# A change to a kernel

A Trainium2 kernel in raw Bass. Each change is traced through the code before it is run; then its result is given, and at the end why.

## The inputs

From the reference program:

~~~python
D_MODEL = 1024
BATCH = 1
SEQ = 512
DEPTH = 1
DEC_BATCH = 8
DEC_SEQ = 1
PAST_LEN = 2048
PAGE_SIZE = 128
HEAD_DIM = 64
N_HEADS = D_MODEL // HEAD_DIM
N_KV = 4
HPG = N_HEADS // N_KV
CMP_STRIDE = 16
CMP_BLOCK = 2 * CMP_STRIDE
CMP_HIDDEN = HEAD_DIM
SEL_BLOCK = 64
N_SELECT = 16
WINDOW = 512
Q_BLOCK = 128
S5_WIDTH = D_MODEL // 2
S5_CH = 16
S5_GROUPS = S5_WIDTH // S5_CH
S5_STATE = 64
D_FF = 4 * D_MODEL
D_Q = N_HEADS * HEAD_DIM
D_KV = N_KV * HEAD_DIM
D_IN = D_Q + 6 * D_KV + 3 * N_HEADS + S5_WIDTH + 2 * D_MODEL
SPLITS = [D_Q, D_Q + 6 * D_KV, D_Q + 6 * D_KV + 3 * N_HEADS, D_Q + 6 * D_KV + 3 * N_HEADS + S5_WIDTH]
EPS = 1e-6
NEG = -1e30
FORCE = 1e4
WIN_CACHE = min(WINDOW, PAST_LEN)
N_PAGES = PAST_LEN // PAGE_SIZE
N_PHYS = DEC_BATCH * N_PAGES + max(1, (DEC_BATCH * N_PAGES) // 4)
kernel_name = 'nsa_s5_gated_hybrid_step'
~~~

The reference program's inputs, by name, type and shape:

~~~text
x_prompt: float32 [1, 512, 1024]
x_sample: float32 [8, 1, 1024]
cache_kv_cmp: float32 [160, 128, 2, 4, 64]
cache_kv_slc: float32 [160, 128, 2, 4, 64]
state_kv_win: float32 [8, 512, 2, 4, 64]
state_s5: float32 [8, 32, 64, 2]
page_table: int32 [8, 16]
norm_mix_pre: float32 [1024]
norm_mix_post: float32 [1024]
norm_mlp_pre: float32 [1024]
norm_mlp_post: float32 [1024]
w_in: float32 [1024, 5168]
cmp_pe_k: float32 [32, 64]
cmp_w1_k: float32 [32, 64, 64]
cmp_w2_k: float32 [64, 64]
cmp_pe_v: float32 [32, 64]
cmp_w1_v: float32 [32, 64, 64]
cmp_w2_v: float32 [64, 64]
s5_a_re: float32 [32, 64]
s5_a_im: float32 [32, 64]
s5_log_dt: float32 [32]
s5_b_re: float32 [32, 64, 16]
s5_b_im: float32 [32, 64, 16]
s5_c_re: float32 [32, 16, 64]
s5_c_im: float32 [32, 16, 64]
s5_d: float32 [512]
s5_w_glu: float32 [512, 512]
s5_b_glu: float32 [512]
w_branch_nsa: float32 [1024, 1024]
w_branch_s5: float32 [512, 1024]
w_out: float32 [1024, 1024]
w_mlp_up: float32 [1024, 4096]
w_mlp_down: float32 [4096, 1024]
~~~

## The kernel

This version passes the check below. Parts that the changes do not touch are left out, as marked.

~~~python
from contextlib import ExitStack
import numpy as np
import concourse.bass as bass
from concourse import mybir
ALU = mybir.AluOpType
ACT = mybir.ActivationFunctionType
AX = mybir.AxisListType.X
F32 = mybir.dt.float32
BF16 = mybir.dt.bfloat16
I32 = mybir.dt.int32
P = 128
D = 1024
KD = D // P
T = 512
TT = T // P
NB = 8
NT = T + NB
HALF = NT // 2
PAGE = 128
N_PAGES = 16
N_PHYS = 160
NG, HPG, DH = 4, 4, 64
NH = NG * HPG
KVW = 2 * NG * DH
STRIDE = 16
NCH = N_PAGES * PAGE // STRIDE
NC = NCH - 1
NCP = T // STRIDE - 1
SELB = 64
NSEL = 33
TOPK = 16
WIN = 512
G5, N5, C5 = 32, 64, 16
NST = G5 // 2
FF = 4096
KF = FF // P
EPS = 1e-6
NEG = -1e30
FORCE = 1e4
C_KV = 1024
C_GN = C_KV + 3 * KVW
C_U = C_GN + 3 * NH
C_GM = C_U + 512
TWO_PI = 2.0 * np.pi
RND = 12582912.0
SLOT = 4096
NS = 3
CO_ID = 0
CO_MASK = CO_ID + P
CO_CMASK = CO_MASK + P
CO_ROWV = CO_CMASK + TT * NCP
CO_HSUM = CO_ROWV + TT
CO_HSUMT = CO_HSUM + 32
CO_BM = CO_HSUMT + P
CO_BMT = CO_BM + NB
CO_HM = CO_BMT + P
CO_ROW = CO_HM + NH
CO_GM16 = CO_ROW + 2
CO_PG = CO_GM16 + 4 * NB
CO_N = CO_PG + 4
# ... lines 61 to 81 left out
MLP_SEQ = [("up", 0), ("up", 1), ("down", 0), ("up", 2), ("down", 1), ("up", 3), ("down", 2), ("down", 3)]
SU = [(kind, 0, x) for x in range(4) for kind in ("ga", "gb", "na", "s5")] + [("out", 0, x) for x in range(4)]
W_OUT, W_UP = 16, 20
SU += [(kind, c, x) for kind, c in MLP_SEQ for x in range(4)]
W_END = len(SU) - 4
# ... lines 87 to 105 left out
PLAN = stream_plan()
SLAB = {(k, a): n for n, (k, a, _, _) in enumerate(PLAN)}
def landed_counts(who):
    counts, total = [], [0] * NS
    for n, entry in enumerate(PLAN):
        total[n % NS] += 16 * entry[2 + who]
        counts.append(total[n % NS])
    return counts
LANDED = [landed_counts(0), landed_counts(1)]
# ... lines 115 to 133 left out
HEAD_UNITS, REST_UNITS = projection_units()
UNITS = HEAD_UNITS + REST_UNITS
N_UNITS_A = len(UNITS)
SLOT_AFTER = (4, 10, 13, 17, 19, 24, 27, 29, 32, 36, 39, 40, 41, 42, 44)
def output_order():
    at = {}
    for q in range(4):
        i = 4 * q
        at[i + 3] = [(i, 0), (i, 1), (i + 1, 0)]
        at[i + 4] = [(i + 1, 1), (i + 2, 0)]
        at[i + 5] = [(i + 2, 1), (i + 3, 0)]
        at[i + 6] = [(i + 3, 1)]
    return at
Y_AT = output_order()
N_SLOTS = NST + 3
KV_TILES = [(c, m) for c in range(3) for m in range(4)]
def build(nc, a):
    with ExitStack() as ctx:
        def sb(name, shape, dt=F32):
            return ctx.enter_context(nc.sbuf_tensor(name, shape, dt))
        def sem(name):
            return ctx.enter_context(nc.semaphore(name))
# ... lines 156 to 160 left out
        QO = sb("QO", [P, 2 * KD * NT])
        KVU = sb("KVU", [P, 12 * NT])
        kvs = sb("kvs", [NB, 3 * KVW])
        R = sb("R", [P, 17920])
# ... lines 165 to 173 left out
        def tiny(n):
            used[0] += n
            assert used[0] <= 1696
            return small[:, used[0] - n:used[0]]
# ... lines 178 to 200 left out
        PS = ctx.enter_context(nc.psum_tensor("PS", [P, 8, 512], F32))
# ... lines 202 to 291 left out
        os5_ready = sem("os5_ready")
        mix_ready = sem("mix_ready")
        sig_ready = sem("sig_ready")
        to_ready = sem("to_ready")
        tu_ready = sem("tu_ready")
        tm_ready = sem("tm_ready")
        gain_in = sem("gain_in")
        x2_in = sem("x2_in")
# ... lines 300 to 305 left out
        pr_copied = sem("pr_copied")
# ... lines 307 to 324 left out
        BBT = R[:, 0:4096].rearrange("p (r i c) -> p r i c", r=2, i=NST)
        CCT = R[:, 4096:8192].rearrange("p (r i c) -> p r i c", r=2, i=NST)
        BBP = R[:, 8192:12288].rearrange("p (r i c) -> p r i c", r=2, i=NST)
        CCP = R[:, 12288:16384].rearrange("p (r i c) -> p r i c", r=2, i=NST)
        TAB = R[:, 8192:16384].rearrange("p (s r i t) -> p s r i t", s=2, r=2, i=4)
        WK = R[:, 16384:16896]
        STS = QO[:, KD * NT:KD * NT + 256].rearrange("p (c r) -> p c r", r=2)
        STP = QO[0:NST, KD * NT + 256:KD * NT + 512].rearrange("p (c r) -> p c r", r=2)
# ... lines 333 to 340 left out
        UPB = [(WK[:, 160 + 32 * k:176 + 32 * k], WK[:, 176 + 32 * k:192 + 32 * k]) for k in range(5)]
        EXT = (PS[:, 6, :], QO[:, 1040:1552])
        BAS = KVU[:, 4 * NT:4 * NT + 2048].rearrange("p (r i t) -> p r i t", r=2, i=NST)
        BAK = R[:, 16896:17920].rearrange("p (r i t) -> p r i t", r=2, i=NST // 2)
# ... lines 345 to 347 left out
        BU_BANK = (4, 5, 7)
# ... lines 349 to 351 left out
        XT = QO[:, KD * NT:KD * NT + 4096].rearrange("p (s c) -> p s c", s=8)
        w1c = R[:, 0:4096].rearrange("p (k c) -> p k c", k=2)[:, :, 0:1024].rearrange("p k (s h) -> p k s h", s=8)
        w2 = R[:, 1024:1088]
        SH = R[:, 3680:4192]
        PRE = R[:, 4192:4704]
        GEL = R[:, 4704:5216]
# ... lines 358 to 360 left out
        ROWST = R[:, 9824:9824 + 6144].rearrange("p (w c) -> p w c", w=3)
        QP = R[:, 9824:10336].rearrange("p (q b c) -> p q b c", q=2, b=NB)
        SA = R[:, 11872:13921]
        SW = R[:, 13921:14434]
        SC = R[:, 14434:14563]
        IMP = R[0:32, 14564:14697]
        SSEL = R[0:32, 14700:14733]
        SELX = R[:, 14740:14773]
        GH = R[:, 14780:14828]
        CMPA = R[0:32, 14828:15917].rearrange("p (j i) -> p j i", j=NSEL)
        CMPB = R[0:32, 1536:2625].rearrange("p (j i) -> p j i", j=NSEL)
        TIE = R[0:32, 2625:3714].rearrange("p (j i) -> p j i", j=NSEL)
        PTA = R[:, 1536:4096].rearrange("p (g c) -> p g c", c=P)
        PTN = R[0:NB, 4096:4352].rearrange("p (r c) -> p r c", r=2)
        PTC = R[:, 4352:4480]
        PNB = R[:, 4480:4496].rearrange("p (r b) -> p r b", r=2)
        OD = R[:, 4496:5008].rearrange("p (x d) -> p x d", d=DH)
        OS = R[:, 5008:5136].rearrange("p (b d) -> p b d", d=DH)
        KCZ = R[:, 16672:16796].rearrange("p (q j n) -> p q j n", q=2, j=2)
        PP = R[:, 9824:11872].rearrange("p (s r c) -> p s r c", s=2, r=2)
        PTP = R[:, 11872:13920].rearrange("p (s k c) -> p s k c", s=2, k=2)
        VZ = R[:, 0:1024].rearrange("p (g h d) -> p g h d", g=NG, h=HPG)
        PTPC = [R[:, c:c + 512].rearrange("p (g c) -> p g c", g=NG) for c in (14784, 15296, 15808, 1024)]
        PCF = R[:, 5216:5216 + TT * NH * 32].rearrange("p (t h n) -> p t h n", t=TT, h=NH)
        PCP = PCF[:, :, :, 0:NCP]
        sgl = R[:, 0:4 * NT].rearrange("p (k t) -> p k t", t=NT)
        RES = [KVU[:, 2 * NT * j:2 * NT * j + 2 * NT].rearrange("p (s t) -> p s t", s=2) for j in range(4)]
        mT = R[:, 14 * NT:22 * NT].rearrange("p (k t) -> p k t", t=NT)
        zo = R[:, 0:8 * NT].rearrange("p (k t) -> p k t", t=NT)
        TO = R[:, 4160:7280].rearrange("p (i k t) -> p i k t", i=3, k=4)
        TU = R[:, 2080:3640].rearrange("p (i k t) -> p i k t", i=3, k=2)
# ... lines 392 to 396 left out
        F = R[:, 0:2 * KD * NT].rearrange("p (s k t) -> p s k t", s=2, k=KD)
        TF = R[:, 8320:11440].rearrange("p (i k t) -> p i k t", i=3, k=4)
        TH = R[:, 11440:14560].rearrange("p (i k t) -> p i k t", i=3, k=4)
        WSB = [R[:, 14560:16608], QO[:, 0:2048], QO[:, 5 * D:7 * D]]
        CXB = [[R[:, c:c + HALF] for c in (16608, 16868, 17128, 17388)],
               [QO[:, c:c + HALF] for c in (2048, 2308, 2568, 2828)],
               [R[:, c:c + HALF] for c in (4160, 4420, 4680, 4940)],
               [KVU[:, c:c + HALF] for c in (4160, 4420, 4680, 5760)]]
        def weight_sums(w):
            ws = WSB[0 if w % 2 == 0 else 1 if w < W_OUT else 2].rearrange("p (i k c) -> p i k c", i=4, k=4)
            return [ws[:, j, 0:2] if SU[w][0] == "s5" else ws[:, j] for j in range(4)]
        def unit_work(w):
            return CXB[0 if w % 2 == 0 else 1 if w < W_OUT else 2 if w < W_UP else 3]
        yacc = KVU[:, 0:KD * NT].rearrange("p (k t) -> p k t", t=NT)
        ytp = R[:, 0:TT * D].rearrange("p (t d) -> p t d", d=D)
        yts = R[0:NB, 8320:8320 + D]
        def unit_blocks(w):
            kind, c, x = SU[w]
            lo, hi = slice(0, HALF), slice(HALF, NT)
            if w < W_OUT:
                dst = RES[("ga", "gb", "na", "s5").index(kind)]
                return dst[:, 0, lo], dst[:, 0, hi], dst[:, 1, lo], dst[:, 1, hi]
            dst = zo if kind == "out" else F[:, c % 2] if kind == "up" else yacc
            return dst[:, 2 * x, lo], dst[:, 2 * x, hi], dst[:, 2 * x + 1, lo], dst[:, 2 * x + 1, hi]
        YT_AFTER = {W_OUT + 1: (0, (0, 1)), W_OUT + 2: (0, (2, 3)), W_OUT + 3: (0, (6, 7)),
                    W_END + 1: (1, (0, 1)), W_END + 2: (1, (2, 3)), W_END + 3: (1, (6, 7))}
        YT_INSIDE = {W_OUT + 3: (0, (4, 5)), W_END + 3: (1, (4, 5))}
        NONE = (0, ())
        YT_BASE = (W_OUT, W_END)
        def yt_tiles(table, w):
            g, tiles = table.get(w, NONE)
            return [(g, m) for m in tiles]
        BANK_USES = []
# ... lines 430 to 434 left out
        BANK_AT = {use: i for i, use in enumerate(BANK_USES)}
        def bank_of(*use):
            return PS[:, BANK_AT[use] % 8, :]
        def product_of(w, i):
            return bank_of("p", w, i)[:, 0:HALF]
        def unit_weights(w):
            kind, c, x = SU[w]
            if w < W_OUT:
                n = SLAB[("gate" if kind in ("ga", "gb") else "branch", (x,))]
                at, nk = {"ga": (0, 8), "gb": (2048, 8), "na": (0, 8), "s5": (2048, 4)}[kind]
                S, c0 = slab(n)[:, at:at + 256 * nk].rearrange("p (k c) -> p k c", k=nk), 0
            else:
                n, nk = SLAB[(kind, (x // 2,) if kind == "out" else (c, x // 2))], KD
                S, c0 = slab(n).rearrange("p (k c) -> p k c", k=KD), 2 * P * (x % 2)
            lo, hi = slice(0, nk // 2), slice(nk // 2, nk)
            return (n, S[:, lo, c0:c0 + P], S[:, hi, c0:c0 + P], S[:, lo, c0 + P:c0 + 2 * P],
                    S[:, hi, c0 + P:c0 + 2 * P])
        def adds_up(w):
            return SU[w][0] == "down" and SU[w][1] > 0
        def slab(n):
            return stream[:, n % NS, :]
        def slab_page(arg, x, keys):
            b = 2 * (x // 4) + arg[1] if keys else 4 * arg[1] + x // 4
            return b * N_PAGES + 4 * arg[0] + x % 4
        def wait_slab(eng, n):
            if PLAN[n][2]:
                eng.wait_ge(slab_in[n % NS], LANDED[0][n])
            if PLAN[n][3]:
                eng.wait_ge(rows_in[n % NS], LANDED[1][n])
        def pair(u):
            return PS[:, 2 * (u % 2):2 * (u % 2) + 2, :]
        def halves(ap):
            return ap.rearrange("p (h t) -> p h t", h=2)
        UA = N_UNITS_A
        U_GLU = UA
        CB = [NB] + list(range(NB))
        CW = [(0, NB, 0, kind) for kind in range(2)]
        CW += [(1 + b, b, half, kind) for b in range(NB) for half in range(2) for kind in range(2)]
        KR = [(q, 2 * jj + bh, p) for q in range(5) for bh in range(2) for p in range(2) for jj in range(4)]
        TASKS = [(t, p, h, r, 2 if t < 2 else 1) for t in range(TT) for p in range(2)
                 for h in range(0, HPG, 2 if t < 2 else 1) for r in range(2)]
        NTK = len(TASKS)
        R_SE, R_IMP, R_SEL, R_SA = 9, 14, 30, 73
        R_CS = [34 + 10 * t for t in range(TT)]
        R_CE = [r + 5 for r in R_CS]
        PT_BANK = (5, 6, 7, 5, 6, 7, 5, 6, 7, 5)
        V_STEPS = [(kind, bh, q) for bh in range(2) for kind, q in
                   [("own", 0), ("win", 0)] + [("page", q) for q in range(4)]]
        V_AT = {1 + 4 * i: step for i, step in enumerate(V_STEPS)}
        def softmaxes(n):
            nx = TASKS[n][4]
            return [(nx * j + x, x, j, 256 * x) for x in range(nx) for j in range(2)]
        def score_block(n, j, c0):
            t = TASKS[n][0]
            return PS[:, 2 * (n % 2) + j, c0:c0 + P * (t + 1)]
        def scale_probs(eng, n, i, x, j, c0):
            t, p, h, r, nx = TASKS[n]
            col = 3 * ((2 * p + j) * HPG + h + x) + 1 + r
            k = 4 * (n % 2) + i
            S = PP[:, n % 2, j, c0:c0 + P * (t + 1)]
            return eng.tensor_scalar(S, S, ainv[:, k:k + 1], gtm[:, t, col:col + 1], ALU.mult, ALU.mult)
        def blocks(n, ap, w):
            if TASKS[n][4] == 1:
                return ap[:, 0:w].unsqueeze(1)
            return ap.rearrange("p (x c) -> p x c", x=2)[:, :, 0:w]
        def out_block(n):
            t, p, h, r, nx = TASKS[n]
            return oT[:, 4 * p + h:4 * p + h + nx, P * t:P * t + P]
        block = ctx.enter_context(nc.Block())
        @block.sync
        def _(sp):
# ... lines 506 to 513 left out
            def small_loads():
                for dst, name in ((s5d, "s5_d"), (bglu, "s5_b_glu")):
                    sp.dma_start(dst[:, :], a[name].rearrange("(k p) -> p k", p=P),
                                 allow_slow_non_contiguous=True).then_inc(vec_in, 16)
                sp.dma_start(pages[:, :], a["page_table"].rearrange("b (o n) -> o (b n)", o=1).to_broadcast(
                    [P, NB * N_PAGES])).then_inc(pages_in, 16)
            def state_load():
                sp.wait_ge(xn_ready, TT + 1)
                sp.dma_start(st0, a["state_s5"].rearrange("b (i g) n r -> (b i) (g n r)", g=2)).then_inc(h0_in, 16)
            wq = a["w_in"].rearrange("(k p) c -> p k c", p=P)
            slc = a["cache_kv_slc"].rearrange("n t k g d -> n t (k g d)")
            def compression_weights():
                sp.wait_ge(bu_full, 9)
                for k, kv in enumerate("kv"):
                    w1 = a[f"cmp_w1_{kv}"].rearrange("(f q s) (e i) h -> f q i (s e) h", f=2, q=4, e=2)
                    pe_ = a[f"cmp_pe_{kv}"].rearrange("(f q s) (e i) -> q i f (s e)", f=2, q=4, e=2)
                    for q in range(4):
                        for f in range(2):
                            col = 64 * (f ^ k)
                            sp.dma_start(w1c[32 * q:32 * q + 32, k, :, col:col + 64], w1[f, q]).then_inc(w1_in, 16)
                            sp.dma_start(peT[32 * q:32 * q + 32, k, f], pe_[q, :, f],
                                         allow_slow_non_contiguous=True).then_inc(w1_in, 16)
                    sp.dma_start(w2[64 * k:64 * k + 64, :], a[f"cmp_w2_{kv}"]).then_inc(w1_in, 16)
            for n, (kind, arg, count, _) in enumerate(PLAN):
# ... lines 538 to 543 left out
                S = slab(n)
# ... lines 545 to 611 left out
        ROWS = [P] * TT + [NB]
        N_PAR = 3
        NORM_UNITS = [(t, half) for t in range(5) for half in range(2)]
        @block.gpsimd
        def _(pool):
            n_ch = [0]
            def link(ins):
                n_ch[0] += 1
                ins.then_inc(pool_ch, 1)
                pool.wait_ge(pool_ch, n_ch[0])
# ... lines 622 to 628 left out
            def extend(out_r, out_i, in_r, in_i, u_r, u_i, wk):
                nc.gpsimd.tensor_tensor(out_r, in_r, u_r, ALU.mult)
                link(nc.gpsimd.tensor_tensor(wk, in_i, u_i, ALU.mult))
                link(nc.gpsimd.tensor_tensor(out_r, out_r, wk, ALU.subtract))
                nc.gpsimd.tensor_tensor(out_i, in_r, u_i, ALU.mult)
                link(nc.gpsimd.tensor_tensor(wk, in_i, u_r, ALU.mult))
                link(nc.gpsimd.tensor_tensor(out_i, out_i, wk, ALU.add))
            def square(to, of):
                (vr, vi), (xr, xi) = to, of
                nc.gpsimd.tensor_tensor(tp0, xi, xi, ALU.mult)
                link(nc.gpsimd.tensor_tensor(tp1, xr, xi, ALU.mult))
                link(nc.gpsimd.tensor_tensor(vr, xr, xr, ALU.mult))
                nc.gpsimd.tensor_tensor(vr, vr, tp0, ALU.subtract)
                link(nc.gpsimd.tensor_tensor(vi, tp1, tp1, ALU.add))
            nc.gpsimd.memset(BAS[:, 0, :, 0:1], 1.0)
# ... lines 644 to 705 left out
            G = nc.gpsimd.tensor_tensor
# ... lines 707 to 727 left out
        def _(act):
            n_ch = [0]
            def link(ins):
                n_ch[0] += 1
                ins.then_inc(act_ch, 1)
                act.wait_ge(act_ch, n_ch[0])
            def root(c0, c1, rows):
                return nc.scalar.activation(ssq[0:rows, c0:c1], ssq[0:rows, c0:c1], ACT.Sqrt, scale=1.0 / D,
                                            bias=epsb[0:rows, :])
            def rms(src, junk_, ready):
                for t, r in enumerate(ROWS):
                    ready(t)
                    link(nc.scalar.activation(junk_[0:r, :], src[0:r, t, :], ACT.Square,
                                              accum_out=ssq[0:r, t:t + 1]))
                    root(t, t + 1, r).then_inc(root_ready, 1)
# ... lines 743 to 762 left out
            for u, unit in enumerate(UNITS):
# ... lines 764 to 766 left out
                if kind == "gemm" and unit[4][0] != "gn":
# ... lines 768 to 781 left out
                    else:
                        dst = zst[:, to[2] % 2, :]
                    ins = nc.scalar.activation(halves(dst), pr[:, :, 0:HALF], ACT.Copy, scale=scale)
                elif kind == "gemm":
                    nc.scalar.activation(gsT[:, 0:HALF], pr[0:3 * NH, 0, 0:HALF], ACT.Sigmoid)
                    nc.scalar.activation(gsT[:, HALF:T], pr[0:3 * NH, 1, 0:T - HALF], ACT.Sigmoid)
                    ins = nc.scalar.activation(gsTs[0:3 * NH, :], pr[0:3 * NH, 1, T - HALF:HALF], ACT.Sigmoid)
                elif kind == "tr":
                    c, m = unit[1:]
# ... lines 791 to 845 left out
            def xt_evac(r, w):
                act.wait_ge(xt_full, r + 1)
                if r >= 8:
                    act.wait_ge(xt_used, r - 7)
                bank = 6 + r % 2
                nc.scalar.activation(XT[:, r % 8, 0:w], PS[:, bank, 0:w], ACT.Copy).then_inc(xt_ready, 1)
            def gelu(k, b):
                w = 4 * (NC if b < NB else NCP)
                act.wait_ge(pre_ready, k + 1)
                if k:
                    act.wait_ge(l2_full, k)
                nc.scalar.activation(GEL[:, 0:w], PRE[:, 0:w], ACT.Gelu_apprx_tanh).then_inc(gelu_ready, 1)
# ... lines 858 to 921 left out
            for m in range(4):
                u = U_GLU + m
                act.wait_ge(pair_full, u + 1)
                nc.scalar.activation(halves(sgl[:, m, :]), pair(u)[:, :, 0:HALF], ACT.Sigmoid,
                                     bias=bglu[:, m:m + 1]).then_inc(pair_free, 1)
            def gates(w):
                if 0 <= w < W_OUT and SU[w][0] in ("ga", "gb"):
                    act.wait_ge(pr_added, 5 * w + 5)
                    act.wait_ge(sum_ready, w + 1)
                    g = RES[("ga", "gb").index(SU[w][0])]
                    nc.scalar.activation(g, g, ACT.Sigmoid).then_inc(sig_ready, 1)
            def row_squares(tiles):
                for g, m in tiles:
                    done = KD * g + m
                    act.wait_ge(yg_ready, done + 1)
                    if done:
                        act.wait_ge(yt_sq, done)
                    for t in range(TT):
                        nc.scalar.activation(sqj[:, t, :], bank_of("t", g, m)[:, P * t:P * t + P], ACT.Square,
                                             accum_out=sqm[:, t, m:m + 1])
                    nc.scalar.activation(sqj[0:NB, TT, :], bank_of("s", g, m)[0:NB, 0:P], ACT.Square,
                                         accum_out=sqm[0:NB, TT, m:m + 1]).then_inc(yt_sq, 1)
            for w in range(len(SU)):
# ... lines 945 to 951 left out
                gates(w - 1)
                if w == W_OUT:
                    act.wait_ge(pr_added, 5 * W_OUT)
                    act.wait_ge(sum_ready, W_OUT)
                    act.dma_start(x1[:, 0:TT, :], a["x_prompt"].rearrange("o (t p) d -> p (o t) d", p=P)
                                  ).then_inc(x2_in, 16)
# ... lines 958 to 979 left out
        def _(dve):
            n_ch = [0]
            def link(ins):
                n_ch[0] += 1
                ins.then_inc(dve_ch, 1)
                dve.wait_ge(dve_ch, n_ch[0])
            V = nc.vector
            V.memset(epsb, EPS).then_inc(eps_ready, 1)
            def pre_norm(first, src, dst, gains, roots, make=None):
                def evac(t):
                    for half in range(2):
                        v = first + 2 * t + half
                        w = ROWS[t]
                        dve.wait_ge(xnt_full, v + 1)
                        V.tensor_tensor(hT[:, 4 * half:4 * half + 4, P * t:P * t + w],
                                        PS[:, 4 + v % 4, 0:4 * w].rearrange("p (k c) -> p k c", k=4),
                                        gains[:, 4 * half:4 * half + 4].unsqueeze(2).to_broadcast([P, 4, w]),
                                        ALU.mult).then_inc(xnt_free, 1)
# ... lines 998 to 1019 left out
            link(V.tensor_scalar(s5t, ang, 1.0 / TWO_PI, None, ALU.mult))
            link(V.tensor_scalar(s5t, s5t, RND, RND, ALU.add, ALU.subtract))
            link(V.scalar_tensor_tensor(ang2, s5t, -6.28125, ang, ALU.mult, ALU.add))
            link(V.scalar_tensor_tensor(ang2, s5t, -(TWO_PI - 6.28125), ang2, ALU.mult, ALU.add))
# ... lines 1024 to 1042 left out
            link(V.tensor_tensor(s5t, s5u, aim, ALU.mult))
            link(V.tensor_tensor(coi, coi, s5t, ALU.subtract))
            link(V.tensor_tensor(coi, coi, den, ALU.mult))
            CR, CI = (x.unsqueeze(2).to_broadcast([P, NST, C5]) for x in (cor, coi))
# ... lines 1047 to 1051 left out
            dve.wait_ge(zero_ready, 1)
            for r, op in ((0, ALU.subtract), (1, ALU.add)):
                for ii in range(4):
                    for g in range(2):
# ... lines 1056 to 1059 left out
            def extend(out_r, out_i, in_r, in_i, u_r, u_i, shape):
                w0, w1 = (e[:, 0:shape[0] * shape[1]].rearrange("p (i t) -> p i t", i=shape[0]) for e in EXT)
                V.tensor_tensor(w0, in_i, u_i, ALU.mult)
                V.tensor_tensor(w1, in_i, u_r, ALU.mult)
                V.tensor_tensor(out_r, in_r, u_r, ALU.mult)
                link(V.tensor_tensor(out_i, in_r, u_i, ALU.mult))
                V.tensor_tensor(out_r, out_r, w0, ALU.subtract)
                link(V.tensor_tensor(out_i, out_i, w1, ALU.add))
            m = 2
# ... lines 1069 to 1088 left out
            def y_evac(q):
                dve.wait_ge(h_used, 4 * q + 4)
                V.scalar_tensor_tensor(uT[:, q, 0:T], uT[:, q, 0:T], s5d[:, q:q + 1], PS[:, 6, 0:T],
                                       ALU.mult, ALU.add).then_inc(y_free, 1)
            def sample_states():
                dve.wait_ge(pair_free, UNITS.index(("bus",)) + 1)
                w4 = [w[:, 0:P].rearrange("p (b i) -> p b i", b=NB) for w in W5[0:4]]
                AR, AI, NI = (x.unsqueeze(1).to_broadcast([P, NB, NST]) for x in (abr, abi, nabi))
# ... lines 1097 to 1117 left out
            for i in range(NST):
# ... lines 1119 to 1132 left out
                r = mag[:, i:i + 1].to_broadcast([P, T])
                link(V.tensor_tensor(xi, xi, t2, ALU.subtract))
                V.tensor_tensor_scan(xr, r, xr, 0.0, ALU.mult, ALU.add)
                link(V.tensor_tensor_scan(xi, r, xi, 0.0, ALU.mult, ALU.add))
# ... lines 1137 to 1139 left out
                link(V.tensor_tensor(t2, st, xi, ALU.mult))
                link(V.tensor_tensor(hr[:, 0:T], hr[:, 0:T], t2, ALU.subtract))
                V.tensor_tensor(hi[:, 0:T], st, xr, ALU.mult)
                link(V.tensor_tensor(t1, ct, xi, ALU.mult))
# ... lines 1144 to 1217 left out
            def compressed(t):
# ... lines 1219 to 1228 left out
                V.tensor_tensor(PCP[:, t], PCP[:, t], cmx.unsqueeze(2).to_broadcast([P, NH, NCP]),
                                ALU.subtract).then_inc(cs_max, 1)
                dve.wait_ge(cs_exp, t + 1)
                link(V.reduce_sum(csm, PCP[:, t], AX))
# ... lines 1233 to 1238 left out
            def selected(q):
                dve.wait_ge(s_full, q + 1)
                link(V.tensor_tensor(SA[:, 512 * q:512 * q + 512].rearrange("p (j t) -> p j t", t=SELB),
                                     PS[:, q, :].rearrange("p (j t) -> p j t", t=SELB),
                                     SELX[:, 8 * q:8 * q + 8].unsqueeze(2).to_broadcast([P, 8, SELB]), ALU.add))
                link(V.reduce_max(pmx[:, q:q + 1], SA[:, 512 * q:512 * q + 512 + (q == 3)], AX))
# ... lines 1245 to 1270 left out
            dve.wait_ge(selx_full, 1)
            V.tensor_scalar(SELX, PS[:, 5, 0:NSEL], 1.0, -NEG, ALU.subtract, ALU.mult).then_inc(selx_read, 1)
            dve.wait_ge(selx_read, 1)
            link(V.tensor_tensor(SA[:, 2048:2049], SC[:, NC:NC + 1], SELX[:, NSEL - 1:NSEL], ALU.add))
# ... lines 1275 to 1303 left out
            for n in range(NTK + 2):
                if n < NTK:
# ... lines 1306 to 1308 left out
                    S = PS[:, bank:bank + 2, :]
                    if nx == 2:
                        S = S.rearrange("p j (x c) -> p (j x) c", x=2)
                    D_ = S[:, :, P * t:P * t + P]
# ... lines 1313 to 1329 left out
                    if m >= 2:
                        dve.wait_ge(ao_full, m - 1)
                    V.tensor_copy(blocks(m, PTP[:, m % 2, 1, :], P * (t + 1)),
                                  blocks(m, PS[:, 6, :], P * (t + 1))).then_inc(at_d, 1)
            dve.wait_ge(slab_used, SLAB[("vpage", (3, 1))] + 1)
            for j in range(4):
                rows = slice(32 * j, 32 * j + NH)
                own = consts[rows, CO_GM16:CO_GM16 + 2 * NG].unsqueeze(2).to_broadcast([NH, 2 * NG, DH])
                ins = V.tensor_tensor(OD[rows], PS[rows, 4, :].rearrange("p (x d) -> p x d", d=DH), own, ALU.mult)
            ins.then_inc(od_ready, 1)
            dve.wait_ge(od_ready, 1)
            V.tensor_reduce(OS, OD.rearrange("p (b g) d -> p b d g", g=NG), AX, ALU.add).then_inc(ot_ready, 1)
            def weight_sum(w, i):
                n, A11, A12, A21, A22 = unit_weights(w)
                S1, S2, S3, S4 = weight_sums(w)
                if i == 0:
                    wait_slab(dve, n)
                    if w >= 2:
                        dve.wait_ge(pr_full, 7 * (w - 2) + 5)
                    link(V.tensor_tensor(S1, A21, A22, ALU.add))
                elif i == 1:
                    link(V.tensor_tensor(S2, S1, A11, ALU.subtract))
                elif i == 2:
                    V.tensor_tensor(S3, A11, A21, ALU.subtract)
                else:
                    V.tensor_tensor(S4, A12, S2, ALU.subtract).then_inc(ws_ready, 1)
            def token_sums(B, to, kh=4):
                B11, B12, B21, B22 = (B[:, k, t] for k in (slice(0, kh), slice(kh, 2 * kh))
                                      for t in (slice(0, HALF), slice(HALF, NT)))
                link(V.tensor_tensor(to[:, 0], B12, B11, ALU.subtract))
                link(V.tensor_tensor(to[:, 1], B22, to[:, 0], ALU.subtract))
                V.tensor_tensor(B12, B22, B12, ALU.subtract)
                return V.tensor_tensor(to[:, 2], B21, to[:, 1], ALU.subtract)
            def row_scales(which):
                dve.wait_ge(yt_sq, KD * which + KD)
                V.tensor_reduce(ssq[:, 0:TT], sqm[:, 0:TT, :], AX, ALU.add)
                V.tensor_reduce(ssq[0:NB, TT:5], sqm[0:NB, TT:5, :], AX, ALU.add).then_inc(ssq_ready, 1)
                dve.wait_ge(root_ready, 6 + 6 * which)
                V.reciprocal(rstd[:, 0:TT], ssq[:, 0:TT])
                link(V.reciprocal(rstd[0:NB, TT:5], ssq[0:NB, TT:5]))
            def add(t):
                r = ROWS[t]
                V.scalar_tensor_tensor(x1[0:r, t, :], ytm[0:r, t, :], rstd[0:r, t:t + 1], x1[0:r, t, :],
                                       ALU.mult, ALU.add).then_inc(x1_ready, 1)
            dve.wait_ge(ao_free, NTK // 2)
            token_sums(hT, TH).then_inc(th_ready, 1)
            for i in range(4):
                weight_sum(0, i)
            dve.wait_ge(pair_free, U_GLU + 4)
            for m in range(4):
                V.tensor_tensor(uT[:, m, :], uT[:, m, :], sgl[:, m, :], ALU.mult).then_inc(os5_ready, 1)
            dve.wait_ge(ot_full, 1)
            dve.wait_ge(s5_store, 32)
            for p in range(2):
                for j in range(2):
                    ins = V.tensor_copy(oT[64 * j:64 * j + 64, 4 * p:4 * p + 4, T:NT],
                                        PS[0:DH, 5, 0:2 * P].rearrange("p (b x) -> p x b", x=32)
                                        [:, 8 * p + 4 * j:8 * p + 4 * j + 4, :])
            ins.then_inc(ot_done, 1)
            dve.wait_ge(ot_done, 1)
            token_sums(oT, TO).then_inc(to_ready, 1)
            dve.wait_ge(os5_ready, 4)
            token_sums(uT, TU, 2).then_inc(tu_ready, 1)
            def yt_gain(g, m):
                dve.wait_ge(yt_full, KD * g + m + 1)
                c = slice(P * m, P * m + P)
                sample = yts[:, c] if g else ytm[0:NB, TT, c]
                prompt = ytp[:, :, c] if g else ytm[:, 0:TT, c]
                V.tensor_tensor(sample, bank_of("s", g, m)[0:NB, 0:P], gain[0:NB, c], ALU.mult)
                V.tensor_tensor(prompt, bank_of("t", g, m).rearrange("p (t c) -> p t c", t=TT),
                                gain[:, c].unsqueeze(1).to_broadcast([P, TT, P]), ALU.mult).then_inc(yg_ready, 1)
            def merge(kind, x):
                if kind == "na":
                    dve.wait_ge(sig_ready, 2 * x + 1)
                    link(V.tensor_tensor(RES[0], RES[0], RES[2], ALU.mult))
                if kind == "s5":
                    dve.wait_ge(sig_ready, 2 * x + 2)
                    link(V.tensor_tensor(RES[1], RES[1], RES[3], ALU.mult))
                    V.tensor_tensor(mT[:, 2 * x:2 * x + 2], RES[0], RES[1], ALU.add).then_inc(mix_ready, 1)
                    dve.wait_ge(mix_ready, x + 1)
            for w, (kind, c, x) in enumerate(SU):
                q1, p5, u2, u3 = unit_work(w)
                C11, C12, C21, C22 = unit_blocks(w)
                more = w + 1 < len(SU)
                def add_product(i, to, other):
                    dve.wait_ge(pr_full, 7 * w + i)
                    V.tensor_tensor(to, product_of(w, i), other, ALU.add).then_inc(pr_added, 1)
                if w >= 2:
                    dve.wait_ge(sum_ready, w - 1)
                dve.wait_ge(pr_copied, 2 * w + 1)
                add_product(3, u2, q1)
                if more:
                    weight_sum(w + 1, 0)
                    weight_sum(w + 1, 1)
                dve.wait_ge(mid_ready, w + 1)
                add_product(4, C12, C12)
                dve.wait_ge(pr_added, 5 * w + 1)
                add_product(5, u3, u2)
                if more:
                    weight_sum(w + 1, 2)
                    weight_sum(w + 1, 3)
                if w in (W_OUT + 1, W_END + 1):
                    dve.wait_ge(gain_in, 16 if w < W_UP else 32)
                for g, m in yt_tiles(YT_INSIDE, w):
                    yt_gain(g, m)
                add_product(6, C11, C11 if adds_up(w) else q1)
                if adds_up(w):
                    dve.wait_ge(sum_ready, w + 1)
                else:
                    dve.wait_ge(pr_added, 5 * w + 3)
                add_product(7, C21, C21 if adds_up(w) else u3)
                dve.wait_ge(pr_added, 5 * w + 5)
                dve.wait_ge(sum_ready, w + 1)
                if kind == "up":
                    f = F[:, c % 2, 2 * x:2 * x + 2, :]
                    V.scalar_tensor_tensor(f, f, 0.0, f, ALU.max, ALU.mult).then_inc(f_ready, 1)
                    dve.wait_ge(f_ready, 4 * c + x + 1)
                if (kind, c, x) == ("up", 0, 3):
                    token_sums(F[:, 0], TF).then_inc(tf_ready, 1)
                if (kind, x) == ("down", 3) and c < 2:
                    token_sums(F[:, (c + 1) % 2], TF).then_inc(tf_ready, 1)
                if (kind, c, x) == ("up", 3, 3):
                    token_sums(F[:, 1], TH).then_inc(tf_ready, 1)
                if w < W_OUT:
                    merge(kind, x)
                if w == W_OUT - 1:
                    token_sums(mT, TH).then_inc(tm_ready, 1)
                for g, m in yt_tiles(YT_AFTER, w):
                    yt_gain(g, m)
                if w == W_UP - 1:
                    row_scales(0)
                    dve.wait_ge(x2_in, 32)
                    pre_norm(10, x1, xn2, gT[:, 1, :], 6, add)
                    dve.wait_ge(xnt_free, 20)
                    token_sums(hT, TH).then_inc(th_ready, 1)
            row_scales(1)
            for t, r in enumerate(ROWS):
                y = ytp[:, t, :] if t < TT else yts
                V.scalar_tensor_tensor(x1[0:r, t, :], y, rstd[0:r, t:t + 1], x1[0:r, t, :],
                                       ALU.mult, ALU.add).then_inc(x1_ready, 1)
        @block.tensor
        def _(pe):
            M = nc.tensor.matmul
            def tp(out, in_, rows=P):
                return nc.tensor.transpose(out, in_, ident[0:rows, 0:rows])
            def norm_transposes(first, src):
                for v0, (t, half) in enumerate(NORM_UNITS):
                    v = first + v0
                    r = ROWS[t]
                    pe.wait_ge(xn_ready, first // 2 + t + 1)
                    if v >= 4:
                        pe.wait_ge(xnt_free, v - 3)
                    for k in range(4):
                        ins = tp(PS[:, 4 + v % 4, r * k:r * k + r],
                                 src[0:r, t % 2, P * (4 * half + k):P * (4 * half + k) + P], r)
                    ins.then_inc(xnt_full, 1)
            def open_pair(u):
                if u >= 2:
                    pe.wait_ge(pair_free, u - 1)
            def gemm(u, lhs, rhs, w=P):
                n = len(lhs)
                for hf in range(2):
                    for k in range(n):
                        ins = M(pair(u)[0:w, hf, 0:HALF], lhs[k], rhs[k][:, HALF * hf:HALF * hf + HALF],
                                start=(k == 0), stop=(k == n - 1))
                return ins
            def back(u, src, w=P):
                for t in range(TT):
                    tp(pair(u)[:, 0, w * t:w * t + w], src[0:w, P * t:P * t + P], w)
                return tp(pair(u)[0:NB, 1, 0:w], src[0:w, T:NT], w)
            pe.wait_ge(consts_in, 16)
            pe.wait_ge(par_in, 16 * N_PAR)
            pe.wait_ge(nat_ready, 1)
            for k in range(3):
                ins = tp(PS[:, 0, NST * k:NST * k + NST], nat[:, k, :], NST)
            ins.then_inc(par_full, 1)
            norm_transposes(0, xn)
            pe.wait_ge(xnt_free, 10)
            last_of = {}
            for u, unit in enumerate(UNITS):
                if unit[0] == "gemm":
                    last_of[SLAB[unit[1]]] = u
            def projection(u, unit):
                open_pair(u)
                if u and UNITS[u - 1] == ("bus",):
                    pe.wait_ge(pair_free, u)
                kind = unit[0]
                pr = pair(u)
                if kind == "gemm":
                    _, key, m, w, to = unit
                    n = SLAB[key]
                    wait_slab(pe, n)
                    width = 512 if w == P else w
                    S = slab(n)[:, 0:KD * width].rearrange("p (k c) -> p k c", c=width)
                    ins = gemm(u, [S[:, k, P * m:P * m + w] for k in range(KD)], [hT[:, k, :] for k in range(KD)], w)
                    ins.then_inc(pair_full, 1)
                    if last_of[n] == u:
                        pe.wait_ge(pair_full, u + 1)
                        pe.sem_inc(slab_used, 1)
                    return
                if kind == "tr":
                    c, m = unit[1:]
                    src = kT[:, 2 * (c - 1) + m, :] if c > 0 and m < 2 else zst[:, m % 2, :]
                    ins = back(u, src)
                elif kind == "trg":
                    for t in range(TT):
                        tp(pr[:, 0, 48 * t:48 * t + 48], gsT[:, P * t:P * t + P], 48)
                    ins = tp(pr[0:NB, 1, 0:48], gsTs[0:48, :], 48)
                elif kind == "bb":
                    _, ri, q = unit
                    pe.wait_ge(bb_ready, 1)
                    for i in range(4):
                        ins = tp(pr[:, 0, P * i:P * i + P], BBP[:, ri, 4 * q + i, :])
                elif kind == "cc":
                    _, ri, q = unit
                    pe.wait_ge(c_in, 16 * 16)
                    for i in range(4):
                        ins = tp(pr[:, 0, P * i:P * i + P], CCP[:, ri, 4 * q + i, :])
                elif kind == "h0":
                    pe.wait_ge(h0_in, 16)
                    for r in range(2):
                        ins = tp(pr[:, 0, P * r:P * r + P], st0[:, r:256:2])
                elif kind == "pos":
                    pe.wait_ge(w1_in, 16 * 34)
                    for s in range(16):
                        f, x = s // 8, s % 8
                        for k in range(2):
                            ins = M(pr[64 * k:64 * k + 64, 0, 0:1], w1c[:, k, x, 64 * (f ^ k):64 * (f ^ k) + 64],
                                    peT[:, k, f, x:x + 1], start=(s == 0), stop=(s == 15))
                elif kind == "ys":
                    pe.wait_ge(hs_ready, 1)
                    for q in range(4):
                        for r in range(2):
                            for ii in range(4):
                                rows = slice(32 * ii, 32 * ii + 32)
                                ins = M(pr[rows, 0, NB * q:NB * q + NB], CCT[:, r, 4 * q + ii, rows],
                                        hSs[:, r, :, 4 * q + ii], start=(r == 0), stop=(r == 1))
                else:
                    pe.wait_ge(pair_free, u)
                    for q in range(4):
                        for r in range(2):
                            for ii in range(4):
                                rows, c0 = slice(32 * ii, 32 * ii + 32), 32 * r + 8 * q
                                ins = M(PS[:, ii, c0:c0 + 8], BBT[rows, r, 4 * q + ii, :], uT[rows, q, T:NT],
                                        start=True, stop=True)
                ins.then_inc(pair_full, 1)
            def s5_slot(i):
                def bu(i, r):
                    rows = slice(32 * (i % 4), 32 * (i % 4) + 32)
                    return M(PS[:, BU_BANK[(2 * i + r) % 3], :], BBT[rows, r, i, :], uT[rows, i // 4, 0:T],
                             start=True, stop=True)
                if i < NST:
# ... lines 1582 to 1640 left out
            def layer2(k):
                n = NC if CB[k] < NB else NCP
                pe.wait_ge(gelu_ready, k + 1)
                M(PS[0:64, 2 * (k % 2), 0:4 * n], w2[0:64, :], GEL[0:64, 0:4 * n], start=True, stop=True)
                for g in range(4):
                    ins = M(PS[0:n, 2 * (k % 2) + 1, 64 * g:64 * g + 64], GEL[64:128, n * g:n * g + n], w2[64:128, :],
                            start=True, stop=True)
                ins.then_inc(l2_full, 1)
# ... lines 1649 to 1663 left out
            def key_t(r):
# ... lines 1665 to 1669 left out
                S = slab(n).rearrange("p (b g c) -> p b g c", b=4, g=4)
# ... lines 1671 to 1678 left out
            def key_s(r0):
                pe.wait_ge(xt_ready, r0 + 4)
                if r0 == 64:
                    pe.wait_ge(sc_max, 1)
                for r in range(r0, r0 + 4):
                    q, b, p = KR[r]
                    jj, bh = b // 2, b % 2
                    M(PS[32 * jj:32 * jj + 32, q, :], QP[:, p, b, :], XT[:, r % 8, :],
                      start=(bh == 0 and p == 0), stop=(bh == 1 and p == 1)).then_inc(xt_used, 1)
                if r0 % 16 == 12:
                    pe.wait_ge(xt_used, r0 + 4)
                    pe.sem_inc(s_full, 1)
# ... lines 1691 to 1715 left out
            def scores(n):
                t, p, h, r, nx = TASKS[n]
                if n >= 2:
                    pe.wait_ge(as_exp, n - 1)
                for i, x, j, c0 in softmaxes(n):
                    ins = M(score_block(n, j, c0), qT[64 * j:64 * j + 64, 4 * p + h + x, P * t:P * t + P],
                            kT[64 * j:64 * j + 64, 2 * r + p, 0:P * (t + 1)], start=True, stop=True)
                ins.then_inc(as_full, 1)
# ... lines 1724 to 1756 left out
                ins.then_inc(ao_full, 1)
            def head_probs(v):
                if v >= 3:
                    pe.wait_ge(pt_ready, v - 2)
                bank = PT_BANK[v]
                if v < 9:
                    for g in range(4):
                        if v < 4:
                            src = PCF[:, v, 4 * g:4 * g + 4, :].rearrange("p h n -> p (h n)")
                        elif v < 8:
                            src = SA[:, P * (4 * v - 16 + g):P * (4 * v - 16 + g) + P]
                        else:
                            src = SW[:, P * g:P * g + P]
                        ins = tp(PS[:, bank, P * g:P * g + P], src)
                else:
                    tp(PS[0:NC, bank, 0:P], SC[:, 0:NC])
                    tp(PS[0:NB, bank, P:2 * P], PNB[:, 0])
                    ins = tp(PS[0:NB, bank, 2 * P:3 * P], PNB[:, 1])
                ins.then_inc(pt_full, 1)
            def rows_of(b):
                return PS[32 * (b % 4):32 * (b % 4) + NH, 4, 256 * (b // 4):256 * (b // 4) + 256]
            def decode_values(kind, bh, q):
                mine = range(4 * bh, 4 * bh + 4)
                if kind == "own":
                    for r in range(2):
                        c0 = KVW * (1 + r) + 256
                        for b in mine:
                            M(rows_of(b), PTN[:, r, NH * b:NH * b + NH], kvs[:, c0:c0 + 256],
                              start=(r == 0), stop=False)
                    for b in mine:
                        M(rows_of(b), PTC[0:NC, NH * b:NH * b + NH], vc[0:NC, b, :], start=False, stop=False)
                    return
                n = SLAB[("winrows", (1, bh)) if kind == "win" else ("vpage", (q, bh))]
                wait_slab(pe, n)
                S = slab(n).rearrange("p (b g c) -> p b g c", b=4, g=4)
                at = 16 if kind == "win" else 4 * q
                for g in range(4):
                    for b in mine:
                        ins = M(rows_of(b), PTA[:, at + g, NH * b:NH * b + NH], S[:, b % 4, g, :],
                                start=False, stop=(kind == "page" and q == 3 and g == 3))
                ins.then_inc(slab_used, 1)
            pe.wait_ge(pcp_ready, TT)
            for v in range(4):
                head_probs(v)
            pe.wait_ge(pa_ready, 1)
            for v in range(4, 8):
                head_probs(v)
            scores(0)
            pe.wait_ge(p_ready, 1)
            head_probs(8)
            head_probs(9)
            pe.wait_ge(pt_ready, 10)
            for n in range(NTK + 3):
                if 1 <= n < NTK:
                    scores(n)
                if 2 <= n <= NTK + 1:
                    probs(n - 2)
                if n == 3:
                    pe.wait_ge(vz_ready, HPG)
                if n >= 3:
                    values(n - 3)
                if n in V_AT:
                    decode_values(*V_AT[n])
            pe.wait_ge(as_exp, NTK)
            n = SLAB[("glu", ())]
            wait_slab(pe, n)
            pe.wait_ge(z_ready, 1)
            S = slab(n)[:, 0:2048].rearrange("p (k c) -> p k c", k=4)
            for m in range(4):
                open_pair(U_GLU + m)
                ins = gemm(U_GLU + m, [S[:, k, P * m:P * m + P] for k in range(4)], [uT[:, k, :] for k in range(4)])
                ins.then_inc(pair_full, 1)
            pe.wait_ge(pair_full, U_GLU + 4)
            pe.sem_inc(slab_used, 1)
            pe.wait_ge(ot_ready, 1)
            for bh in range(2):
                ins = tp(PS[0:DH, 5, P * bh:P * bh + P], OS[:, bh, :])
            ins.then_inc(ot_full, 1)
            pe.wait_ge(pair_free, U_GLU + 4)
            pe.wait_ge(ao_free, NTK // 2)
            def wait_bank(*use):
                at = BANK_AT[use] - 8
                if at < 0:
                    return
                what, w, i = BANK_USES[at]
                if what == "p" and i <= 2:
                    pe.wait_ge(pr_copied, 2 * w + i)
                elif what == "p":
                    pe.wait_ge(pr_added, 5 * w + i - 2)
                else:
                    pe.wait_ge(yt_sq, KD * w + i + 1)
                    pe.wait_ge(yg_ready, KD * w + i + 1)
            def product(w, i, lhs, rhs):
                wait_bank("p", w, i)
                nk = 2 if SU[w][0] == "s5" else 4
                for k in range(nk):
                    ins = M(product_of(w, i), lhs[:, k, :], rhs[:, k, :], start=(k == 0), stop=(k == nk - 1))
                ins.then_inc(pr_full, 1)
            def yt_backs(tiles):
                for g, m in tiles:
                    src = yacc if g else zo
                    if m % 2 == 0:
                        pe.wait_ge(pr_added, 5 * (YT_BASE[g] + m // 2) + 5)
                        pe.wait_ge(sum_ready, YT_BASE[g] + m // 2 + 1)
                    wait_bank("t", g, m)
                    wait_bank("s", g, m)
                    for t in range(TT):
                        tp(bank_of("t", g, m)[:, P * t:P * t + P], src[:, m, P * t:P * t + P])
                    tp(bank_of("s", g, m)[0:NB, 0:P], src[:, m, T:NT]).then_inc(yt_full, 1)
            for w, (kind, c, x) in enumerate(SU):
                if w == W_UP:
                    norm_transposes(10, xn2)
                    pe.wait_ge(xnt_free, 20)
                n, A11, A12, A21, A22 = unit_weights(w)
                S1, S2, S3, S4 = weight_sums(w)
                if kind in ("ga", "gb", "up"):
                    B, TB = hT, TH
                elif kind == "na":
                    B, TB = oT, TO
                    pe.wait_ge(to_ready, 1)
                elif kind == "s5":
                    B, TB = uT, TU
                    pe.wait_ge(tu_ready, 1)
                elif kind == "out":
                    B, TB = mT, TH
                    pe.wait_ge(mix_ready, 4)
                else:
                    B, TB = F[:, c % 2], TH if c == 3 else TF
                    if x == 0:
                        pe.wait_ge(f_ready, 4 * c + 4)
                kh = 2 if kind == "s5" else 4
                B11, B12, B21, B22 = (B[:, k, t] for k in (slice(0, kh), slice(kh, 2 * kh))
                                      for t in (slice(0, HALF), slice(HALF, NT)))
                wait_slab(pe, n)
                product(w, 1, A11, B11)
                pe.wait_ge(ws_ready, w + 1)
                if w in (0, W_UP):
                    pe.wait_ge(th_ready, 1 if w == 0 else 2)
                if w == W_OUT:
                    pe.wait_ge(tm_ready, 1)
                if kind == "down" and x == 0:
                    pe.wait_ge(tf_ready, c + 1)
                product(w, 2, S1, TB[:, 0])
                product(w, 3, S2, TB[:, 1])
                product(w, 4, S4, B22)
                product(w, 5, S3, B12)
                yt_backs(yt_tiles(YT_INSIDE, w))
                if w == 0:
                    pe.wait_ge(ot_done, 1)
                product(w, 6, A12, B21)
                product(w, 7, A22, TB[:, 2])
                if kind in ("gb", "s5") or w >= W_OUT and x % 2 == 1:
                    pe.wait_ge(pr_full, 7 * w + 7)
                    pe.sem_inc(slab_used, 1)
                yt_backs(yt_tiles(YT_AFTER, w))
INPUTS = ["x_prompt", "x_sample", "cache_kv_cmp", "cache_kv_slc", "state_kv_win", "state_s5", "page_table",
          "norm_mix_pre", "norm_mix_post", "norm_mlp_pre", "norm_mlp_post", "w_in",
          "cmp_pe_k", "cmp_w1_k", "cmp_w2_k", "cmp_pe_v", "cmp_w1_v", "cmp_w2_v",
          "s5_a_re", "s5_a_im", "s5_log_dt", "s5_b_re", "s5_b_im", "s5_c_re", "s5_c_im", "s5_d", "s5_w_glu",
          "s5_b_glu", "w_branch_nsa", "w_branch_s5", "w_out", "w_mlp_up", "w_mlp_down"]
KVS = (2, NG, DH)
OUTPUTS = [("y_prompt", (1, T, D)), ("y_sample", (NB, 1, D)),
           ("kv_cmp_prompt", (1, T) + KVS), ("kv_slc_prompt", (1, T) + KVS), ("kv_win_prompt", (1, WIN) + KVS),
           ("s5_prompt", (1, G5, N5, 2)),
           ("kv_cmp_sample", (NB, 1) + KVS), ("kv_slc_sample", (NB, 1) + KVS), ("kv_win_sample", (NB, WIN) + KVS),
           ("s5_sample", (NB, G5, N5, 2))]
def kernel(**inputs):
    import concourse.bacc as bacc
    from concourse.bass_utils import run_bass_kernel_spmd
    nc = bacc.Bacc("TRN2", target_bir_lowering=False, num_devices=1)
    consts, tie = shape_constants()
    arrays, aps = {}, {}
    given = {name: np.ascontiguousarray(inputs[name]) for name in INPUTS}
    given["consts"], given["tie"] = consts, tie
    for name, v in given.items():
        arrays[f"in_{name}"] = v
        aps[name] = nc.dram_tensor(f"in_{name}", v.shape, mybir.dt.from_np(v.dtype), kind="ExternalInput").ap()
    for name, shape in OUTPUTS:
        aps[name] = nc.dram_tensor(f"out_{name}", shape, F32, kind="ExternalOutput").ap()
    build(nc, aps)
    r = run_bass_kernel_spmd(nc, [arrays], core_ids=[0])
    return tuple(r.results[0][f"out_{name}"] for name, _ in OUTPUTS)
~~~

## The check

Each version is built for the chip and then run in the instruction-level simulator with its race detector on. The run must end, and the outputs must be finite and agree with the reference within bounds. A version can fail by a data race, a semaphore race, a deadlock, NaN or inf, wrong values, a read of memory that it has not written, or a refusal by the build. The simulator fills memory that was never written with NaN and refuses most reads of bytes that still belong to an earlier tile.

## Change 1, to the kernel above

~~~diff
--- before.py
+++ after.py
@@ -1452,8 +1452,16 @@
                     token_sums(F[:, 1], TH).then_inc(tf_ready, 1)
                 if w < W_OUT:
                     merge(kind, x)
+                if w == W_OUT - 2:
+                    V.tensor_tensor(TH[:, 0], mT[:, 0:4, HALF:NT], mT[:, 0:4, 0:HALF], ALU.subtract
+                                    ).then_inc(tm_ready, 1)
                 if w == W_OUT - 1:
-                    token_sums(mT, TH).then_inc(tm_ready, 1)
+                    dve.wait_ge(tm_ready, 1)
+                    V.tensor_tensor(TH[:, 1], mT[:, 4:8, HALF:NT], TH[:, 0], ALU.subtract).then_inc(tm_ready, 1)
+                    dve.wait_ge(tm_ready, 2)
+                    V.tensor_tensor(TH[:, 2], mT[:, 4:8, 0:HALF], TH[:, 1], ALU.subtract).then_inc(tm_ready, 1)
+                    V.tensor_tensor(mT[:, 0:4, HALF:NT], mT[:, 4:8, HALF:NT], mT[:, 0:4, HALF:NT], ALU.subtract
+                                    ).then_inc(tm_ready, 1)
                 for g, m in yt_tiles(YT_AFTER, w):
                     yt_gain(g, m)
                 if w == W_UP - 1:
@@ -1879,7 +1887,7 @@
                     pe.wait_ge(tu_ready, 1)
                 elif kind == "out":
                     B, TB = mT, TH
-                    pe.wait_ge(mix_ready, 4)
+                    pe.wait_ge(mix_ready, 2)
                 else:
                     B, TB = F[:, c % 2], TH if c == 3 else TF
                     if x == 0:
@@ -1897,8 +1905,14 @@
                 if kind == "down" and x == 0:
                     pe.wait_ge(tf_ready, c + 1)
                 product(w, 2, S1, TB[:, 0])
+                if w == W_OUT:
+                    pe.wait_ge(tm_ready, 2)
                 product(w, 3, S2, TB[:, 1])
+                if w == W_OUT:
+                    pe.wait_ge(mix_ready, 4)
                 product(w, 4, S4, B22)
+                if w == W_OUT:
+                    pe.wait_ge(tm_ready, 4)
                 product(w, 5, S3, B12)
                 yt_backs(yt_tiles(YT_INSIDE, w))
                 if w == 0:
~~~

### Trace

1. Hunks in order.
   - Hunk 1, DVE unit loop. After `merge`, a subtraction at `w == W_OUT - 2` writes `TH[:, 0]` from `mT[:, 0:4]` and increments `tm_ready`. At `w == W_OUT - 1`, `token_sums(mT, TH)` is replaced by three subtractions into `TH[:, 1]`, `TH[:, 2]` and `mT[:, 0:4, HALF:NT]`. Each increments `tm_ready`, with DVE waits for 1 and 2.
   - Hunk 2, PE. The `out` branch waits for `mix_ready` 2 where it waited for 4.
   - Hunk 3, PE at `w == W_OUT`. New waits: `tm_ready` 2 before product 3, `mix_ready` 4 before product 4, `tm_ready` 4 before product 5. No buffer, bank or pool is added.

2. Unit numbers. `SU` lists ga, gb, na, s5 for x = 0..3, so units 12, 13, 14, 15 are ga, gb, na, s5 with x = 3. `W_OUT` is 16. `merge` writes `mT[:, 2 * x:2 * x + 2]` in the s5 branch only, at w = 3, 7, 11, 15. At w = 14, `mT` blocks 0 to 5 exist. The new line at 14 reads blocks 0 to 3, written at w = 3 and 7, and each of those trips ends with `dve.wait_ge(mix_ready, x + 1)`. The same-engine hazard that the Trainium skill describes for VectorE (a DRAIN does not make a read-after-write safe) is met by that wait.

3. Algebra. In `token_sums`, B11 is `mT[0:4, lo]`, B12 is `mT[0:4, hi]`, B21 is `mT[4:8, lo]`, B22 is `mT[4:8, hi]`. The old results are TH0 = B12 - B11, TH1 = B22 - TH0, B12 = B22 - B12, TH2 = B21 - TH1. The new lines compute TH0 as hi minus lo of 0:4, TH1 as `mT[4:8, hi]` minus TH0, TH2 as `mT[4:8, lo]` minus TH1, and B12 as B22 minus B12. All four agree in operand order. The shapes are [128, 4, 260] throughout, in SBUF, fp32, starting at partition 0, so no operand rule is strained.

4. Is `TH` still being read when TH0 is written one unit earlier? Its readers among the gate units are `ga` and `gb` (`B, TB = hT, TH`), the last being unit 13, product 7. Unit 14 reads `TO` and unit 15 reads `TU`. At w = 14 the DVE has passed `add_product(7, ...)`, which waits for `pr_full` 7*14 + 7 = 105. The counter reaches 98 with unit 13's last product, and the Trainium skill states that matmuls complete in program order. The write-after-read is closed by the wait for 105.

5. Address check. `mT` is R[7280:11440], `TH` is R[11440:14560], `TO` is R[4160:7280], `TU` is R[2080:3640]. TH0 occupies R[11440:12480], which neither `mT` nor the operands of units 14 and 15 touch. The weight sums at 14 and 15 use R[14560:16608] and QO[0:2048], and even-unit work starts at R[16608]. No overlap.

6. DVE chain at w = 15. `merge("s5", 3)` ends with `mix_ready` 4, so blocks 6 and 7 are complete before TH1 reads `mT[4:8]`. `dve.wait_ge(tm_ready, 1)` orders TH0 before TH1's read. It also ends TH0's read of B12 before the in-place subtraction. `dve.wait_ge(tm_ready, 2)` orders TH1 before TH2. TH2 and the B12 subtraction follow without a wait between them, but TH2 touches `mT[4:8, lo]` and `TH[:, 1:3]`, and the other touches `mT[0:4, hi]` and `mT[4:8, hi]`. They share nothing written.

7. `tm_ready` values: TH0 gives 1, TH1 gives 2, TH2 gives 3, B12 gives 4. Could different increments meet a wait? All four printed increments come from the DVE. TH1 is issued only after 1 is reached and TH2 only after 2, so the values 1 and 2 name one instruction each. Nobody waits for 3, and 4 needs all four. No alternative set of increments satisfies any wait.

8. PE operands of unit 16.
   - Product 1 reads B11 = `mT[0:4, lo]`: written for x = 0, 1, guarded by `mix_ready` 2, and never rewritten by the sums.
   - Product 2 reads TH0: the surviving `pe.wait_ge(tm_ready, 1)` stands before it.
   - Product 3 reads TH1: `tm_ready` 2.
   - Product 4 reads B22 = `mT[4:8, hi]`: `mix_ready` 4.
   - Product 5 reads the rewritten B12: `tm_ready` 4.
   - Products 6 and 7 read B21 and TH2, also after 4.

   Units 17 to 19 follow on the same queue after the wait for 4, so the weaker `mix_ready` 2 in their branch costs nothing.

9. What else did the removed early `mix_ready` 4 hold back? Products 1 to 3 of unit 16 may now run while the DVE finishes unit 15.
   - Banks: `wait_bank` looks eight uses back and waits for `pr_copied` or `pr_added`, so each bank's reader is awaited irrespective of `mix_ready`.
   - Weights: `S1` needs `ws_ready` 17. Those sums are written during w = 15 into R[14560:16608], after `pr_full` 7*14 + 5.
   - Slab accounting: unit 15's `slab_used` increment keeps its own `pr_full` 112 wait ahead of unit 16.

10. ACT may now see `pr_full` 113 to 115 earlier. Unit 16 is even, so its work blocks are `CXB[0]`, last used by unit 14, and its outputs are `zo` blocks 0 and 1, R[0:1040]. The DVE tail of unit 15 (the s5 merge and the new subtractions) touches `RES` in KVU, `mT` and `TH`; none overlap these. `sgl` at R[0:2080] was consumed before the units began, and `TU` starts at 2080. The `x1` load keeps its own waits on `pr_added` 80 and `sum_ready` 16, which the change leaves alone. Some ACT lines of this loop are left out, so the reuse of `CXB[0]` cannot be read there in full. Units 12 and 14 reuse the same blocks with no `mix_ready` wait on the PE: `na` waits only for `to_ready`. The reuse therefore cannot have depended on `mix_ready` 4, which closes the question as far as the printed code goes.

11. Deadlock? The PE at unit 16 waits for `tm_ready` 1 (DVE, w = 14), then 2, `mix_ready` 4 and `tm_ready` 4 (DVE, w = 15). The DVE tail at 15 needs `pr_full` 112, `sum_ready` 16 and `sig_ready` 8, which come from unit 15's products and earlier gates. None needs a product of unit 16. The waits run one way only.

12. Weighing. Values, counts and orders all agree. The riskiest new access is the early write of `TH[:, 0]` at w = 14 over sums that unit 13 reads; `dve.wait_ge(pr_full, 7 * w + i)` with i = 7 closes it. What remains is only a possible unseen waiter on `tm_ready` or `mix_ready` in left-out lines. The forecast is a pass.

Verdict before the run: it passes the check (chance of passing: 90 in 100).

### Result

The version passed the check. It also gave the right result on a Trainium2 chip.

## Why change 1 passed

A near version failed with a data race:

~~~text
RaceCondition: Single-core race (core 0)
WRITE(R) without proper synchronization with prior op READ(R) which is PE instruction #2748, but this WRITE is only synchronized with PE instructions through #2743.
Prior Instruction I-12425 :  PE Matmult wait:S[pr_copied]>=15 out=[dt.float32@PS_set+512:[[4096, 128], [1, 260]]] in=[dt.float32@R_set+11440:[[17920, 128], [1, 260]], dt.float32@R_set+14560:[[17920, 128], [1, 128]]] start_tensor_calc=True stop_tensor_calc=False tile_size=(128, 128) tile_position=(0, 0) 
[cut]
~~~

From that version to this one:

~~~diff
--- before.py
+++ after.py
@@ -1453,5 +1453,5 @@
                 if w < W_OUT:
                     merge(kind, x)
-                if w == 7:
+                if w == W_OUT - 2:
                     V.tensor_tensor(TH[:, 0], mT[:, 0:4, HALF:NT], mT[:, 0:4, 0:HALF], ALU.subtract
                                     ).then_inc(tm_ready, 1)
~~~

The fragile access is the write of `TH[:, 0]`, because `TH` still holds the sums of `hT` that the `ga` and `gb` units read (units 0, 1, 4, 5, 8, 9, 12 and 13). `if w == W_OUT - 2:` places the write in trip 14. That trip has already passed `add_product(7, ...)`, whose `dve.wait_ge(pr_full, 7 * w + i)` asks for 105, while unit 13's last product brings `pr_full` to 98. Units 14 and 15 read `TO` and `TU`.

The near version wrote at `w == 7`. There the same wait asks for 56, the end of unit 7, and unit 8 is a `ga` unit that still needs `TH`. The message fits exactly. R+11440 is `TH[:, 0]` and R+14560 is `S1` of an even unit. `pr_copied` 15 is 2 * 7 + 1, the wait for the bank use eight before unit 8's product 2, whose bank is 57 % 8 = 1, offset 512. That matmul is PE #2748, and the write is ordered only through #2743; product 1's four matmuls lie between.

The rule comes from the code's counts and the message: the overwrite must follow the last reader.

The trace in hindsight. The forecast was right. Step 4 decided it: it named unit 13 as the last reader of `TH` and closed the write with the wait for 105 against 98, the hazard that the near version's message shows at unit 8. Steps 6 to 8 recount correctly: `tm_ready` reaches 4, and products 3, 4 and 5 wait for 2, `mix_ready` 4 and 4. Step 10 rested partly on left-out ACT lines, inferring the safe reuse of `CXB[0]` from earlier units; step 12 kept open a waiter in unseen lines. The simulator pass settles both doubts for the simulator, and the right result on the chip agrees.

To carry over. When a write into a shared scratch buffer is moved to an earlier loop trip, list every later unit that still reads the old contents, and check that a wait already passed on the writing engine covers the last of those reads.
